# Earlier staging of the next head's HI weight in two half loads, plus a reordered start-up normalisation and last-head low-part order

A Trainium2 kernel in raw Bass, reviewed for correctness before it was run.

## The reference

~~~python
import math
import jax, jax.numpy as jnp
from jax import lax
import numpy as np
D_MODEL = 1024
BATCH = 1
SEQ = 512
DEPTH = 1
N_META = 16
BLOCK = 128
PAD = BLOCK - N_META
CHUNK = 64
HG_HEADS = D_MODEL // 128
HG_DK = 128
HG_DV = 128
HG_KDIM = HG_HEADS * HG_DK
HG_WIDTH = HG_HEADS * HG_DV
DA_HEADS = D_MODEL // 128
DA_D = 64
DA_WIDTH = DA_HEADS * 2 * DA_D
ROPE_DIM = DA_D // 4
ROPE_THETA = 500000.0
EPS = 1e-6
PROJ_SIZES = (HG_KDIM, HG_KDIM, HG_WIDTH, HG_WIDTH,
              DA_WIDTH, DA_WIDTH, DA_WIDTH, DA_WIDTH, D_MODEL, D_MODEL)
PROJ_WIDTH = sum(PROJ_SIZES)
kernel_name = "hgrn2_diffattn_gated_hybrid"
def rmsnorm(x, g):
    xf = x.astype(jnp.float32)
    y = xf * lax.rsqrt(jnp.mean(xf * xf, axis=-1, keepdims=True) + EPS)
    return (y * g.astype(jnp.float32)).astype(x.dtype)
def split_heads(a, n_heads):
    b, l, w = a.shape
    return a.reshape(b, l, n_heads, w // n_heads).transpose(0, 2, 1, 3)
def merge_heads(a):
    b, h, l, dh = a.shape
    return a.transpose(0, 2, 1, 3).reshape(b, l, h * dh)
def rope_partial(x, pos):
    half = ROPE_DIM // 2
    inv = ROPE_THETA ** (-jnp.arange(half, dtype=jnp.float32) * 2.0 / ROPE_DIM)
    ang = pos.astype(jnp.float32)[:, None] * inv[None, :]
    cos = jnp.cos(ang).astype(x.dtype)
    sin = jnp.sin(ang).astype(x.dtype)
    x1, x2, xp = x[..., :half], x[..., half:ROPE_DIM], x[..., ROPE_DIM:]
    return jnp.concatenate([x1 * cos - x2 * sin, x2 * cos + x1 * sin, xp], axis=-1)
def hgrn2_chunked(q, logf, k, v):
    B, H, L, DK = q.shape
    DV = v.shape[-1]
    n = L // CHUNK
    def to_chunks(a):
        return a.reshape(B, H, n, CHUNK, a.shape[-1]).transpose(2, 0, 1, 3, 4)
    causal = jnp.tril(jnp.ones((CHUNK, CHUNK), dtype=bool))[None, None, :, :, None]
    def step(S, inp):
        qb, gb, kb, vb = inp
        b = jnp.cumsum(gb, axis=2)
        rel = b[:, :, :, None, :] - b[:, :, None, :, :]
        dec = jnp.where(causal, jnp.exp(jnp.minimum(rel, 0.0)), 0.0)
        A = jnp.einsum('bhtd,bhsd,bhtsd->bhts', qb, kb, dec)
        o = (jnp.einsum('bhts,bhsv->bhtv', A, vb)
             + jnp.einsum('bhtd,bhdv->bhtv', qb * jnp.exp(b), S))
        bl = b[:, :, -1:, :]
        S_new = (jnp.exp(bl[:, :, 0, :])[..., None] * S
                 + jnp.einsum('bhsd,bhsv->bhdv', kb * jnp.exp(bl - b), vb))
        return S_new, o
    S0 = jnp.zeros((B, H, DK, DV), jnp.float32)
    _, oc = lax.scan(step, S0, (to_chunks(q), to_chunks(logf), to_chunks(k), to_chunks(v)))
    return oc.transpose(1, 2, 0, 3, 4).reshape(B, H, L, DV)
def diff_attention(q1, k1, q2, k2, v, lam):
    L = q1.shape[2]
    d = q1.shape[-1]
    n = L // BLOCK
    scale = d ** -0.5
    key_idx = jnp.arange(L)
    valid_key = key_idx >= PAD
    def block(i):
        s0 = i * BLOCK
        qb1 = lax.dynamic_slice_in_dim(q1, s0, BLOCK, axis=2)
        qb2 = lax.dynamic_slice_in_dim(q2, s0, BLOCK, axis=2)
        qidx = s0 + jnp.arange(BLOCK)
        mask = valid_key[None, :] & (key_idx[None, :] <= qidx[:, None])
        def probs(qb, kk):
            s = jnp.einsum('bhqd,bhkd->bhqk', qb, kk).astype(jnp.float32) * scale
            return jax.nn.softmax(jnp.where(mask, s, -1e30), axis=-1)
        p = probs(qb1, k1) - lam * probs(qb2, k2)
        return jnp.einsum('bhqk,bhkv->bhqv', p.astype(v.dtype), v)
    out = lax.map(block, jnp.arange(n))
    B, H = q1.shape[0], q1.shape[1]
    return out.transpose(1, 2, 0, 3, 4).reshape(B, H, L, v.shape[-1])
def setup_inputs(seed: int = 0) -> dict:
    key = jax.random.key(seed)
    ks = jax.random.split(key, 14)
    f32 = jnp.float32
    nrm = lambda k, shape, s: jax.random.normal(k, shape, f32) * s
    return {
        "x": nrm(ks[0], (BATCH, SEQ, D_MODEL), 1.0),
        "meta_tokens": nrm(ks[1], (N_META, D_MODEL), 1.0),
        "norm_g": 1.0 + nrm(ks[2], (DEPTH, D_MODEL), 0.02),
        "w_in": nrm(ks[3], (DEPTH, D_MODEL, PROJ_WIDTH), D_MODEL ** -0.5),
        "hg_lb_logits": nrm(ks[4], (DEPTH + 1, HG_KDIM), 0.5),
        "hg_norm_g": 1.0 + nrm(ks[5], (DEPTH, HG_DV), 0.02),
        "da_lambda": nrm(ks[6], (DEPTH, 4, DA_D), 0.1),
        "da_norm_g": 1.0 + nrm(ks[7], (DEPTH, 2 * DA_D), 0.02),
        "w_branch_a": nrm(ks[8], (DEPTH, HG_WIDTH, D_MODEL), HG_WIDTH ** -0.5),
        "w_branch_b": nrm(ks[9], (DEPTH, DA_WIDTH, D_MODEL), DA_WIDTH ** -0.5),
        "w_out": nrm(ks[10], (DEPTH, D_MODEL, D_MODEL), D_MODEL ** -0.5),
        "final_g": 1.0 + nrm(ks[11], (D_MODEL,), 0.02),
    }
def reference(x, meta_tokens, norm_g, w_in, hg_lb_logits, hg_norm_g, da_lambda,
              da_norm_g, w_branch_a, w_branch_b, w_out, final_g):
    B, S, D = x.shape
    dt = x.dtype
    h = jnp.concatenate([jnp.zeros((B, PAD, D), dt),
                         jnp.broadcast_to(meta_tokens.astype(dt)[None], (B, N_META, D)),
                         x], axis=1)
    Lp = h.shape[1]
    idx = jnp.arange(Lp)
    valid = idx >= PAD
    pos = jnp.maximum(idx - PAD, 0)
    offs = [int(o) for o in np.cumsum(PROJ_SIZES)[:-1]]
    lb_all = jnp.cumsum(jax.nn.softmax(hg_lb_logits.astype(jnp.float32), axis=0), axis=0)
    for l in range(DEPTH):
        u = rmsnorm(h, norm_g[l])
        proj = jnp.einsum('bld,de->ble', u, w_in[l])
        hq, hf, hi, hz, aq, ak, av, az, ga, gb = jnp.split(proj, offs, axis=-1)
        lb = lb_all[l]
        f = lb + (1.0 - lb) * jax.nn.sigmoid(hf.astype(jnp.float32))
        f = jnp.where(valid[None, :, None], f, 1.0)
        kA = 1.0 - f
        oA = hgrn2_chunked(split_heads(hq.astype(jnp.float32), HG_HEADS),
                           split_heads(jnp.log(f), HG_HEADS),
                           split_heads(kA, HG_HEADS),
                           split_heads(hi.astype(jnp.float32), HG_HEADS))
        oA = merge_heads(rmsnorm(oA.astype(dt), hg_norm_g[l]))
        yA = jnp.einsum('blw,wd->bld', oA * jax.nn.silu(hz), w_branch_a[l])
        lam_init = 0.8 - 0.6 * math.exp(-0.3 * l)
        lp = da_lambda[l].astype(jnp.float32)
        lam = jnp.exp(jnp.sum(lp[0] * lp[1])) - jnp.exp(jnp.sum(lp[2] * lp[3])) + lam_init
        qh = split_heads(aq, DA_HEADS)
        kh = split_heads(ak, DA_HEADS)
        vh = split_heads(av, DA_HEADS)
        q1 = rope_partial(qh[..., :DA_D], pos)
        q2 = rope_partial(qh[..., DA_D:], pos)
        k1 = rope_partial(kh[..., :DA_D], pos)
        k2 = rope_partial(kh[..., DA_D:], pos)
        oB = diff_attention(q1, k1, q2, k2, vh, lam)
        oB = merge_heads(rmsnorm(oB, da_norm_g[l]) * (1.0 - lam_init))
        yB = jnp.einsum('blw,wd->bld', oB * jax.nn.silu(az), w_branch_b[l])
        m = jax.nn.sigmoid(ga) * yA + jax.nn.sigmoid(gb) * yB
        h = h + jnp.einsum('bld,de->ble', m, w_out[l])
    out = rmsnorm(h, final_g)
    return out[:, PAD + N_META:, :]
_drawn_inputs = setup_inputs
def setup_inputs(seed=0):
    import zlib
    import numpy as np
    out = dict(_drawn_inputs(seed))
    spreads = {}
    factors = {'norm_g': 3.44, 'hg_norm_g': 8.0, 'da_norm_g': 8.0, 'final_g': 2.827}
    for name, (base, spread) in spreads.items():
        noise = np.random.default_rng([zlib.crc32(name.encode()), seed]).standard_normal(out[name].shape)
        drawn = base * np.exp(spread * noise) if base else spread * noise
        out[name] = __import__('jax').numpy.asarray(drawn.astype(out[name].dtype))
    for name, factor in factors.items():
        out[name] = (out[name] * factor).astype(out[name].dtype)
    return out
~~~

## The kernel before

This version passed the check below.

Parts that the change does not touch are left out, as marked.

~~~python
import numpy as np
import concourse.bass as bass
from concourse import mybir
F32 = mybir.dt.float32
F32R = mybir.dt.float32r
BF16 = mybir.dt.bfloat16
U8 = mybir.dt.uint8
ALU = mybir.AluOpType
ACT = mybir.ActivationFunctionType
AX = mybir.AxisListType
P = 128
D = 1024
SEQ = 512
META = 16
TOK = META + SEQ
KT = D // P
HEADS = D // P
CH = SEQ // P
NT = CH + 1
EPS = 1e-6
LAM_INIT = 0.2
DA_D = 64
SCALE = DA_D ** -0.5
ROPE_DIM = DA_D // 4
ROPE_THETA = 500000.0
NEG = -1e30
HUGE = 3e38
LEVELS = [1 << i for i in range(7)]
X_ORDER = (0, 1, CH, 2, 3)
HQ, HF, HI, HZ, AQ, AK, AV, AZ, GA, GB = (i * D for i in range(10))
UNIT = 1024
BLK = 512
SLOTS = 8
RAW = 2
UNITS = 4
COLS = (HI, HZ, AV, AZ)
PAIRS = ((HF, HQ), (AK, AQ))
PARTS = 7
PER_HEAD = 2 * UNITS + 2 * PARTS
HI_ORDER = (0, 3, 1, 2, 4, 5, 6)
BY_VECTOR = (0, 1, 2, 5, 6)
LOWS = len(BY_VECTOR)
GATE_LOWS = (0, 3, 1, 2, 4, 5, 6)
FIRST = 2 * UNITS
GATES = KT - 2
G0 = FIRST + PER_HEAD * HEADS
B0 = G0 + PARTS * GATES
ORDER = [(d, 0) for d in range(4)] + [(d, 1) for d in range(4)] + [(d, j) for d in range(4, KT) for j in range(2)]
BRANCH_UNITS = len(ORDER)
ALL_UNITS = BRANCH_UNITS + 8
Y_BANKS = ((3, 0, 1, 2), (4, 5, 6, 7))
OUT_BANKS = ((3, 4, 0, 5), (1, 6, 2, 7))
SLOTS_A_HEAD = 8 * UNITS + 4 * PARTS
HG_STEPS = ["l1", "l2", "l4", "l8", "l16", "l32", "l64", "keys", "values", "sums", "out", "turn"]
AT_STEPS = ["s0", "s1", "values", "t0", "s2", "a0", "t1", "a1", "t2", "s3", "a2", "t3", "a3", "turn"]
HG, AT = len(HG_STEPS), len(AT_STEPS)
HG_AT = dict(zip(HG_STEPS, (2, 7, 11, 14, 17, 20, 23, 26, 30, 33, 36, 42)))
AT_AT = dict(zip(AT_STEPS, (21, 21, 30, 33, 33, 36, 37, 40, 42, 44, 46, 51, 53, 59)))
# ... lines 59 to 80 left out
def build(nc, x, meta_tokens, norm_g, w_in, lb_logits, hg_norm_g, da_lambda, da_norm_g,
# ... lines 82 to 172 left out
    ps = nc.alloc_psum_tensor("ps", [P, 8, 512], F32)
    def bank(i):
        return ps[:, i, :]
    B_HG, B_S, B_T, B_A = 3, 4, 6, 7
    PAIR = ps[:, 0:2, 0:TOK // 2]
    def level_bank(e):
        return B_S + 1 if e in (2, 4) else B_HG
    sem = nc.alloc_semaphore
    ident_in, norm_in, meta_in, rows_ready, tables_in = (sem(n) for n in (
        "ident_in", "norm_in", "meta_in", "rows_ready", "tables_in"))
    x_loaded = [sem(f"x_loaded{i}") for i in range(CH)]
    xres_loaded = sem("xres_loaded")
    left_stored, right_stored = sem("left_stored"), sem("right_stored")
    w_loaded = [sem(f"w_loaded{i}") for i in range(2 * RAW)]
    slot_free = sem("slot_free")
    hi_ready, lo_ready, w_used = sem("hi_ready"), sem("lo_ready"), sem("w_used")
    hi_first, lo_first = sem("hi_first"), sem("lo_first")
    sums, pair_hi, pair_lo = sem("sums"), sem("pair_hi"), sem("pair_lo")
    early_loaded, late_loaded = sem("early_loaded"), sem("late_loaded")
    base_loaded = [sem(f"base_loaded{i}") for i in range(2)]
    s1_added, s3_added, adds_begun = sem("s1_added"), sem("s3_added"), sem("adds_begun")
    unit_neg, part_neg = sem("unit_neg"), sem("part_neg")
    unit_added = [sem(f"unit_added{i}") for i in range(3)]
    part_added = [sem(f"part_added{i}") for i in range(2)]
    p1_saved, p5_saved, comb, c11_taken, k_tanh, g_tanh = (sem(n) for n in ("p1_saved", "p5_saved", "comb", "c11_taken", "k_tanh", "g_tanh"))
    t1_sum, t3_sum, t_hi_ready, t_ready = sem("t1_sum"), sem("t3_sum"), sem("t_hi_ready"), sem("t_ready")
    t2_sum, t4_sum = sem("t2_sum"), sem("t4_sum")
    oahi_ready, oalo_ready = sem("oahi_ready"), sem("oalo_ready")
    v_pre, a_pre, g_pre, pe_pre = sem("v_pre"), sem("a_pre"), sem("g_pre"), sem("pe_pre")
    u_ready_hi, u_ready_lo = sem("u_ready_hi"), sem("u_ready_lo")
    x_squared, x_ms, x_rstd, x_normed, x_turned = (sem(n) for n in (
        "x_squared", "x_ms", "x_rstd", "x_normed", "x_turned"))
    sec_taken = sem("sec_taken")
    dve_own = sem("dve_own")
    k_ready, lvl_ready, lvl_taken = sem("k_ready"), sem("lvl_ready"), sem("lvl_taken")
    hg_done, at_done = sem("hg_done"), sem("at_done")
    ktok_ready, va_ready, st_ready = sem("ktok_ready"), sem("va_ready"), sem("st_ready")
    vb_ready = sem("vb_ready")
    rotated, rothi_ready = sem("rotated"), sem("rothi_ready")
# ... lines 212 to 217 left out
    o_done, o_taken, o_sq, o_half, o_gained, o_ms, o_rstd, y_left, y_right = (sem(n) for n in (
        "o_done", "o_taken", "o_sq", "o_half", "o_gained", "o_ms", "o_rstd", "y_left", "y_right"))
    def made(h, i):
        return FIRST + PER_HEAD * h + i + 1
    def blk(a, i):
        i %= SLOTS
        return a[:, i // 2, i % 2 * BLK:(i % 2 + 1) * BLK]
    def raw_at(r):
        return w_raw[:, r, :] if r < RAW else w_raw2[:, r - RAW, :]
    def sum_at(r):
        return (w_sum if r < RAW else w_sum2)[:, :]
    def part_src(r, j):
        return (raw_at(r)[:, 0:BLK], sum_at(r), raw_at(r + 1)[:, 0:BLK], raw_at(r)[:, BLK:],
                raw_at(r + 1)[:, BLK:], raw_at(r)[:, 0:BLK], raw_at(r)[:, BLK:])[j]
    def of_gates(q):
        return isinstance(q, int) and q >= 2 * HEADS
    def lows_before(q):
        return LOWS * 2 * HEADS + PARTS * (q - 2 * HEADS) if of_gates(q) else LOWS * q
    def bank_of(q, i):
        return bank(i + 3 if of_gates(q) and q % 2 == 0 else i)
    def low_done(q, j):
        if of_gates(q):
            return pair_lo, lows_before(q) + GATE_LOWS.index(j) + 1
        if j not in BY_VECTOR:
            return part_added[j - 3], 16 * q + 16
        return pair_lo, LOWS * q + BY_VECTOR.index(j) + 1
    def unit_hi(act, r, loads, slot, free, negate=False):
        act.wait_ge(w_loaded[r], 16 * loads)
        if free is not None:
            act.wait_ge(w_used, free)
        act.activation(w_hi[:, slot, :], raw_at(r), ACT.Copy).then_inc(hi_ready, 1)
        if negate:
            act.activation(w_lo[:, slot, :], raw_at(r), ACT.Copy, scale=-1.0).then_inc(unit_neg, 1)
    def unit_lo(eng, n, r, slot, ready):
        eng.wait_ge(hi_ready, n)
        eng.tensor_tensor(w_lo[:, slot, :], raw_at(r), w_hi[:, slot, :].bitcast(F32), ALU.subtract).then_inc(ready, 1)
    def half_hi(act, half, loads, free):
        act.wait_ge(w_loaded[0], 16 * loads)
        act.wait_ge(w_used, free)
        act.activation(blk(w_hi, half), w_raw[:, 0, half * BLK:(half + 1) * BLK], ACT.Copy)             .then_inc((hi_first, hi_ready)[half], 1)
    def half_lo(dve, half, ready):
        dve.wait_ge((hi_first, hi_ready)[half], ready)
        ins = dve.tensor_tensor(blk(w_lo, half), w_raw[:, 0, half * BLK:(half + 1) * BLK], blk(w_hi, half).bitcast(F32),
                                ALU.subtract)
        ins.then_inc((lo_first, lo_ready)[half], 1)
    def part_hi(act, q, j, r, loads, i, free):
        if j in (5, 6):
            act.wait_ge(sums, 2 * q + j - 4)
        elif j == 1:
            act.wait_ge(s1_added, 16 * q + 16)
        elif j == 2:
            act.wait_ge(s3_added, 16 * q + 16)
        elif j == 3 and of_gates(q) and q == 2 * HEADS:
            act.wait_ge(late_loaded, 16)
        else:
            act.wait_ge(w_loaded[r + 1 if j == 4 else r], 16 * loads)
        act.wait_ge(w_used, free)
        act.activation(blk(w_hi, i), part_src(r, j), ACT.Copy).then_inc(pair_hi, 1)
        if j not in BY_VECTOR and not of_gates(q):
            act.activation(blk(w_lo, i), part_src(r, j), ACT.Copy, scale=-1.0).then_inc(part_neg, 1)
    def part_lo(dve, q, j, r, i):
        dve.wait_ge(pair_hi, PARTS * q + HI_ORDER.index(j) + 1)
        dve.tensor_tensor(blk(w_lo, i), part_src(r, j), blk(w_hi, i).bitcast(F32), ALU.subtract).then_inc(pair_lo, 1)
    def sum_2(dve, q, r):
        dve.wait_ge(s1_added, 16 * q + 16)
        dve.wait_ge(s3_added, 16 * q + 16)
        dve.wait_ge(*low_done(q, 0))
        a_11 = raw_at(r)[:, 0:BLK]
        dve.tensor_tensor(a_11, sum_at(r), a_11, ALU.add).then_inc(sums, 1)
    def sum_4(dve, q, r):
        dve.wait_ge(*low_done(q, 3))
        dve.wait_ge(sums, 2 * q + 1)
        a_12 = raw_at(r)[:, BLK:]
        dve.tensor_tensor(a_12, raw_at(r)[:, 0:BLK], a_12, ALU.add).then_inc(sums, 1)
    def walk(t, at_e, *dims):
        return bass.AP(t.tensor, t.offset + at_e, [list(t.ap[0])] + [list(d) for d in dims])
    HALF = SEQ // 2
# ... lines 295 to 315 left out
    with block:
        @block.sync
        def _(sp):
            def load(r, src):
                sp.dma_start(raw_at(r), src.rearrange("u p n -> p (u n)")).then_inc(w_loaded[r], 16)
            def columns(h, col, r):
                load(r, w_in[bass.ds(h + col // P, 1), :, :])
            def half_block(h, col, r, half):
                cols = slice(half * BLK, (half + 1) * BLK)
                return sp.dma_start(raw_at(r)[:, cols],
                                    w_in[bass.ds(h + col // P, 1), :, cols].rearrange("u p n -> p (u n)"))
            def base_21(h, col, r):
                sp.dma_start(sum_at(r), w_in[bass.ds(h + col // P, 1), :, 0:BLK].rearrange("u p n -> p (u n)")) \
                    .then_inc(base_loaded[r // RAW], 16)
            def units_of_head(h):
                sp.wait_ge(lo_ready, UNITS + h + 1)
                sp.sem_inc(slot_free, 1)
                columns(h, AV, 0)
                sp.wait_ge(unit_added[0], 16 * h + 16)
                sp.sem_inc(slot_free, 1)
                columns(h, AZ, 1)
            def pair_of_head(h, r, h_next, cols):
                q = 2 * h + r
                if r == 0:
                    base_21(h_next, cols[1], 0)
                    sp.wait_ge(unit_added[1], 16 * h + 16)
                    sp.sem_inc(slot_free, 1)
                else:
                    sp.wait_ge(sums, 2 * q - 1)
                    sp.wait_ge(pair_lo, LOWS * (q - 1) + 3)
                    sp.sem_inc(slot_free, 1)
                    base_21(h_next, cols[1], 0)
                    sp.wait_ge(pair_lo, LOWS * q)
                    sp.sem_inc(slot_free, 1)
                columns(h_next, cols[0], 0)
                if r == 0:
                    sp.wait_ge(unit_added[2], 16 * h + 16)
                else:
                    sp.wait_ge(part_added[1], 16 * q)
                sp.sem_inc(slot_free, 1)
                columns(h_next, cols[1], 1)
            for i in range(CH):
                sp.dma_start(x_in[:, i, :], x[i * P:(i + 1) * P, :]).then_inc(x_loaded[i], 16)
                if i == 1:
                    columns(0, HF, 0)
            columns(0, HQ, 1)
            sp.dma_start(rows_in[0:2 * HEADS, :], lb_logits.rearrange("r (h p) -> (r h) p", p=P)) \
                .then_inc(rows_ready, 16)
            sp.dma_start(rows_in[2 * HEADS:2 * HEADS + 1, :], hg_norm_g).then_inc(rows_ready, 16)
            sp.dma_start(rows_in[2 * HEADS + 1:2 * HEADS + 2, :], da_norm_g).then_inc(rows_ready, 16)
            sp.dma_start(lam_in[:, :, :].rearrange("p r d -> p (r d)"),
                         da_lambda.rearrange("l r d -> l (r d)").to_broadcast([P, 4 * DA_D])) \
                .then_inc(tables_in, 16)
            sp.dma_start(masks[:, :, :, :], c_masks.rearrange("p e r i t -> p e r (i t)")).then_inc(tables_in, 16)
            sp.dma_start(rope[:, :, :], c_rope).then_inc(tables_in, 16)
            sp.dma_start(bias[:, :], c_bias).then_inc(tables_in, 16)
            sp.wait_ge(lo_ready, 1)
            columns(0, AK, 0)
            sp.wait_ge(lo_ready, 2)
            columns(0, AQ, 1)
            sp.wait_ge(lo_ready, 3)
            columns(0, HI, 0)
            sp.wait_ge(lo_ready, 4)
            columns(0, HZ, 1)
            with sp.Fori(0, HEADS - 1) as h:
                units_of_head(h)
                pair_of_head(h, 0, h + 1, PAIRS[0])
                pair_of_head(h, 1, h + 1, PAIRS[1])
                sp.wait_ge(pair_lo, LOWS * 2 * (h + 1))
                sp.sem_inc(slot_free, 1)
                columns(h + 1, HI, 0)
                sp.wait_ge(part_added[1], 32 * h + 32)
                sp.sem_inc(slot_free, 1)
                columns(h + 1, HZ, 1)
            units_of_head(HEADS - 1)
            pair_of_head(HEADS - 1, 0, 0, (GA, GB))
            pair_of_head(HEADS - 1, 1, 1, (GA, GB))
            for n in range(GATES):
                q, r = 2 * HEADS + n, n % 2 * RAW
                if n == 0:
                    sp.wait_ge(pair_lo, LOWS * (q - 1) + 3)
                    half_block(n + 2, GB, r + 1, 0).then_inc(early_loaded, 16)
                    sp.wait_ge(sums, 2 * q - 1)
                    base_21(n + 2, GB, r)
                    sp.wait_ge(pair_lo, LOWS * q - 1)
                    half_block(n + 2, GA, r, 0).then_inc(w_loaded[r], 16)
                    sp.wait_ge(part_added[1], 16 * q)
                    half_block(n + 2, GB, r + 1, 1).then_inc(w_loaded[r + 1], 16)
                    sp.wait_ge(pair_lo, LOWS * q)
                    half_block(n + 2, GA, r, 1).then_inc(late_loaded, 16)
                    continue
# ... lines 407 to 410 left out
                else:
                    sp.wait_ge(pair_lo, lows_before(q - 1))
                base_21(n + 2, GB, r)
                columns(n + 2, GB, r + 1)
# ... lines 415 to 417 left out
            for u, (d, j) in enumerate(ORDER):
                if u < 4:
                    q = 2 * HEADS + GATES - 2 + u // 2
                    sp.wait_ge(pair_lo, lows_before(q + 1))
                else:
                    sp.wait_ge(lo_ready, UNITS + HEADS + u - 3)
# ... lines 424 to 438 left out
        def _(pool):
# ... lines 440 to 448 left out
            def add_unit(h, n, r, slot):
                pool.wait_ge(unit_neg, 3 * h + n + 1)
                pool.sem_inc(adds_begun, 1)
                pool.dma_start(w_lo[:, slot, :], raw_at(r), accum_op=ALU.add).then_inc(unit_added[n], 16)
            def add_s3(q, r, loads):
                pool.wait_ge(w_loaded[r], 16 * loads)
                if of_gates(q) and q == 2 * HEADS:
                    pool.wait_ge(early_loaded, 16)
                else:
                    pool.wait_ge(w_loaded[r + 1], 16 * loads)
                pool.sem_inc(adds_begun, 1)
                pool.dma_start(raw_at(r + 1)[:, 0:BLK], raw_at(r)[:, 0:BLK], accum_op=ALU.add).then_inc(s3_added, 16)
            def add_s1(q, r, loads):
                bases = q + 1
                if isinstance(q, int) and q >= 2 * HEADS:
                    bases = 2 * HEADS + (q - 2 * HEADS) // 2 + 1 if r == 0 else (q - 2 * HEADS) // 2 + 1
                pool.wait_ge(base_loaded[r // RAW], 16 * bases)
                pool.wait_ge(w_loaded[r + 1], 16 * loads)
                pool.sem_inc(adds_begun, 1)
                pool.dma_start(sum_at(r), raw_at(r + 1)[:, BLK:], accum_op=ALU.add).then_inc(s1_added, 16)
            def add_part(q, j, r, i):
                pool.wait_ge(part_neg, 2 * q + j - 2)
                pool.sem_inc(adds_begun, 1)
                pool.dma_start(blk(w_lo, i), part_src(r, j), accum_op=ALU.add).then_inc(part_added[j - 3], 16)
            def rstd_pow(n):
                pool.wait_ge(ms_ready, n)
                pool.tensor_tensor(rstd[:, 0:CH], ms[:, 0:CH], half_neg[:, 0:CH], ALU.pow).then_inc(rstd_ready, 1)
            def head(h, last):
                def low(r, j):
# ... lines 478 to 509 left out
            for t in range(CH):
                pool.wait_ge(o_ms, t + 1)
                pool.tensor_tensor(rstd[:, t:t + 1], ms[:, t:t + 1], half_neg[:, 0:1], ALU.pow).then_inc(o_rstd, 1)
        @block.tensor
        def _(pe):
            def three(dst, w, rhs, start, stop):
                pe.matmul(dst, w[0], rhs[0], start=start, stop=False, skip_group_check=True)
                pe.matmul(dst, w[0], rhs[1], start=False, stop=False, skip_group_check=True)
                return pe.matmul(dst, w[1], rhs[0], start=False, stop=stop, skip_group_check=True)
            def turn_x(n):
                i = X_ORDER[n]
                pe.wait_ge(x_normed, n + 1)
                if i == CH:
                    pe.wait_ge(v_pre, 1)
                elif n > 2:
                    pe.wait_ge(u_ready_lo, n - 2)
                for k in range(KT):
                    if i == CH:
                        t = pe.transpose(bank(3)[:, k * META:(k + 1) * META], x_in[0:META, CH, k * P:(k + 1) * P],
                                         ident[0:META, 0:META])
                    else:
                        t = pe.transpose(bank(4 + 2 * (i % 2) + k // 4)[:, (k % 4) * P:(k % 4 + 1) * P],
                                         x_in[:, i, k * P:(k + 1) * P], ident[:, :])
                t.then_inc(x_turned, 1)
            def recurrent_out(s, b):
                if s == 1:
                    t = bank(2)[:, b * HALF:(b + 1) * HALF]
                else:
                    t = ps[:, b, b * META:META + HALF]
                return t.rearrange("p (c t) -> p c t", t=P) if b else t
            def recurrent_in(s, b, k):
# ... lines 541 to 561 left out
            def unit(h, j, k):
# ... lines 563 to 576 left out
                section(4 + j, j, [k], 10 * h + 8)
            def part(q, j, half, i, lo_done, meta):
                from_ = 0 if meta else META
                if half == 0:
# ... lines 581 to 601 left out
            def pair_part(h, r, step, last_head):
# ... lines 603 to 615 left out
                if r == 0 and step in (2, 4, 8, 10):
                    pe.wait_ge(t_ready, (2, 4, 8, 10).index(step) + 1)
                part(q, j, step % 2, 2 * UNITS + PARTS * r + j, low_done(q, j), not last_head)
            def half_section(s, half):
# ... lines 620 to 825 left out
            for t in range(CH):
                for c in range(4):
                    if t == 0:
                        pe.wait_ge(lo_ready, UNITS + HEADS + BRANCH_UNITS + 4 + c + 1)
                    last = project(1, c, t)
                last.then_inc(o_done, 1)
        @block.scalar
        def _(act):
            act.dma_start(ident[:, :], c_ident).then_inc(ident_in, 16)
            act.dma_start(g_in[:, :], norm_g.to_broadcast([P, D])).then_inc(norm_in, 16)
            act.dma_start(x_in[0:META, CH, :], meta_tokens).then_inc(meta_in, 16)
            act.wait_ge(g_pre, 1)
            act.activation(warm, half_neg, ACT.Square)
            act.sem_inc(og_ready, 2)
            act.sem_inc(hg_done, HG)
            act.sem_inc(at_done, AT)
            act.sem_inc(gate_ready, 2)
            def square_x(n):
                i = X_ORDER[n]
                m = P if i < CH else META
                act.wait_ge(*((x_loaded[i], 16) if i < CH else (meta_in, 16)))
                if n > 0:
                    act.wait_ge(x_squared, n)
                act.activation(x_sq[0:m, :], x_in[0:m, i, :], ACT.Square, accum_out=ss[0:m, i:i + 1]) \
                    .then_inc(x_squared, 1)
            def turned_x(n):
                i = X_ORDER[n]
                act.wait_ge(x_turned, n + 1)
                if i == CH:
                    act.activation(uT_hi[:, :, 0:META], bank(3)[:, 0:KT * META].rearrange("p (k t) -> p k t", k=KT),
                                   ACT.Copy).then_inc(u_ready_hi, 1)
                    return
                for g in range(2):
                    ins = act.activation(uT_hi[:, 4 * g:4 * g + 4, META + i * P:META + (i + 1) * P],
                                         bank(4 + 2 * (i % 2) + g).rearrange("p (k t) -> p k t", k=4), ACT.Copy)
                ins.then_inc(u_ready_hi, 1)
            square_x(0)
            square_x(1)
# ... lines 864 to 880 left out
            def first_take(s):
# ... lines 882 to 894 left out
                elif s == 2:
                    act.activation(pair(kT[:, :]), PAIR, ACT.Copy).then_inc(sec_taken, 1)
                    act.wait_ge(sec_taken, 3)
                    act.sem_inc(c11_taken, 1)
                else:
                    act.activation(qT[:, :], bank(2), ACT.Copy).then_inc(sec_taken, 1)
                    act.wait_ge(sec_taken, 4)
                    act.sem_inc(comb, 1)
            def take(h, s):
                act.wait_ge(w_used, made(h, 2 * (s - 4) + 1))
                if s == 4:
                    act.wait_ge(hg_done, hg(h - 1, "values"))
                    act.activation(vT_a[:, 0:META], ps[:, 0, 0:META], ACT.Copy)
                    act.activation(pair(vT_a[:, META:]), ps[:, 0:2, META:META + HALF], ACT.Copy).then_inc(sec_taken, 1)
                elif s == 6:
                    act.wait_ge(at_done, atn(h - 1, "t0"))
                    act.activation(pair(vT_b[:, :]), PAIR, ACT.Copy).then_inc(sec_taken, 1)
                else:
                    act.wait_ge(gate_ready, 2 * h + (2 if s == 5 else 3))
                    act.activation(th_z[:, :], bank(2), ACT.Tanh, scale=0.5).then_inc(th_ready, 1)
            def t_high(i, sum_, n):
                act.wait_ge(sum_, n)
                act.activation(t_hi[:, i, :, :], t_raw[:, i, :, :], ACT.Copy).then_inc(t_hi_ready, 1)
            act.wait_ge(g_pre, 5)
            unit_hi(act, 1, 2, 2, None)
# ... lines 920 to 927 left out
            def save_p1(q, used):
                act.wait_ge(w_used, used)
                act.wait_ge(comb, 10 + 5 * q)
                act.activation(p16[:, :], bank_of(q, 0)[:, META:META + HALF], ACT.Copy).then_inc(p1_saved, 1)
            def save_p5(q, used):
                act.wait_ge(w_used, used)
                act.activation(p75[:, :], bank_of(q, 2)[:, 0:HALF], ACT.Copy).then_inc(p5_saved, 1)
            def gate_11(d, q, used):
                act.wait_ge(w_used, used)
# ... lines 937 to 954 left out
            def probs_out(h, b):
# ... lines 956 to 959 left out
                act.activation(pT[0:META, CH, :], bank(B_T if b < CH - 1 else B_A)[0:META, 3 * P:], ACT.Copy) \
                    .then_inc(pT_ready, 1)
            def values_out(h, b, v, done, step, ready):
                act.wait_ge(done, step)
                act.activation(v[:, 0:CH, :].rearrange("p c d -> p (c d)"), bank(b), ACT.Copy).then_inc(ready, 1)
            def rotated_hi(h, n):
                act.wait_ge(rotated, 2 * h + n + 1)
                act.activation((kT_hi, qT_hi)[n][:, :], (kT, qT)[n][:, :], ACT.Copy).then_inc(rothi_ready, 1)
            def part_of_head(h, r, j):
                part_hi(act, 2 * h + r, j, 0, UNITS * h + 5 + r, 2 * UNITS + PARTS * r + j, made(h, PARTS * r + j))
            def head(h, last):
                def c_11(r):
                    act.wait_ge(w_used, made(h, 2 * UNITS + PARTS * r + 3))
                    if last:
                        gate_11(r, 2 * h + r, made(h, 2 * UNITS + PARTS * r + 3))
# ... lines 975 to 1025 left out
                p_1(1)
                p_5(1)
                parts(1, 6)
                if last:
                    gate_rest(0, 2 * h)
                else:
                    act.wait_ge(comb, 10 + 10 * h + 5)
                    act.activation(kk[:, META + HALF:], kk[:, META + HALF:], ACT.Tanh, scale=0.5).then_inc(k_tanh, 1)
                probs_out(h, 3)
                if last:
                    gate_hi(0, 0)
                square(h, 1, B_A, at_done, atn(h, "a3"))
                c_11(1)
                if last:
                    gate_hi(0, 3, 1)
                else:
                    half_hi(act, 0, UNITS * h + 7, made(h, 16))
                    half_hi(act, 1, UNITS * h + 7, made(h, 17))
                    unit_hi(act, 1, UNITS * h + 7, 1, made(h, 19), True)
            def gate_hi(n, *js):
                r = n % 2 * RAW
                loads = 35 + n // 2 if r == 0 else 1 + n // 2
                for j in js:
                    part_hi(act, 2 * HEADS + n, j, r, loads, 6 + PARTS * n + j, G0 + PARTS * n + j + 1 - SLOTS)
            head(0, False)
            with act.Fori(0, HEADS - 2) as i:
# ... lines 1052 to 1058 left out
            def split_hi(branch, e):
                hi, full = ((oa_hi, oa), (ob_hi, ob))[branch]
                act.activation(hi[:, 2 * e:2 * e + 2, :], full[:, 2 * e:2 * e + 2, :], ACT.Copy).then_inc(oahi_ready, 1)
            for n in range(GATES):
                q, at_n = 2 * HEADS + n, G0 + PARTS * n
# ... lines 1064 to 1091 left out
            def merge_hi(d):
                act.wait_ge(m_sum, d + 1)
                act.activation(m_hi[:, d, :], t_m[:, 0, :], ACT.Copy, scale=0.5).then_inc(mhi_ready, 1)
            for u, (d, j) in enumerate(ORDER):
                branch_hi(u + 4)
# ... lines 1097 to 1119 left out
        def _(dve):
            own = [0]
            def pre(ins):
                own[0] += 1
                ins.then_inc(v_pre, 1)
                return own[0]
            def norm_x(n):
                i = X_ORDER[n]
                m = P if i < CH else META
                dve.wait_ge(x_rstd, n + 1)
                if n == 0:
                    dve.wait_ge(norm_in, 16)
                dve.scalar_tensor_tensor(x_in[0:m, i, :], x_in[0:m, i, :], rstd[0:m, i:i + 1], g_in[0:m, :],
                                         ALU.mult, ALU.mult).then_inc(x_normed, 1)
            def mean_x(n):
                i = X_ORDER[n]
                m = P if i < CH else META
                dve.wait_ge(x_squared, n + 1)
                dve.tensor_scalar(ms[0:m, i:i + 1], ss[0:m, i:i + 1], 1.0 / D, EPS, ALU.mult, ALU.add) \
                    .then_inc(x_ms, 1)
            def turned_x(n):
                i = X_ORDER[n]
                dve.wait_ge(u_ready_hi, n + 1)
                if i == CH:
                    dve.tensor_tensor(uT_lo[:, :, 0:META], bank(3)[:, 0:KT * META].rearrange("p (k t) -> p k t", k=KT),
                                      uT_hi[:, :, 0:META].bitcast(F32), ALU.subtract).then_inc(u_ready_lo, 1)
                    return
                for g in range(2):
                    lo, hi = (a[:, 4 * g:4 * g + 4, META + i * P:META + (i + 1) * P] for a in (uT_lo, uT_hi))
                    ins = dve.tensor_tensor(lo, bank(4 + 2 * (i % 2) + g).rearrange("p (k t) -> p k t", k=4),
                                            hi.bitcast(F32), ALU.subtract)
                ins.then_inc(u_ready_lo, 1)
            mean_x(0)
            mean_x(1)
            norm_x(0)
            norm_x(1)
            mean_x(2)
            norm_x(2)
            turned_x(0)
            mean_x(3)
            dve.wait_ge(pe_pre, 1)
            pre(dve.tensor_copy(lbt, bank(3)[:, 256:256 + 2 * HEADS + 2]))
            turned_x(1)
            norm_x(3)
            unit_lo(dve, 1, 0, 3, lo_ready)
            turned_x(2)
            mean_x(4)
            norm_x(4)
            turned_x(3)
            unit_lo(dve, 2, 1, 0, lo_ready)
            turned_x(4)
            unit_lo(dve, 3, 0, 1, lo_ready)
            dve.wait_ge(tables_in, 64)
# ... lines 1173 to 1215 left out
            OWN = 60
# ... lines 1217 to 1230 left out
            first = [0]
            def first_mark(ins):
                first[0] += 1
                ins.then_inc(dve_own, 1)
            def first_chain(ins):
                first_mark(ins)
                dve.wait_ge(dve_own, first[0])
# ... lines 1238 to 1284 left out
            def add_halves(dst, left, op):
# ... lines 1286 to 1288 left out
                dve.tensor_tensor(dst, left, right, op).then_inc(comb, 1)
            def gate_low(n, *js):
                for j in js:
                    part_lo(dve, 2 * HEADS + n, j, n % 2 * RAW, 6 + PARTS * n + j)
            def head(h, last):
                count = [0]
                def chained():
                    dve.wait_ge(dve_own, OWN * (h + 1) + count[0])
                def mark(ins):
                    count[0] += 1
                    ins.then_inc(dve_own, 1)
                def chain(ins):
                    mark(ins)
                    chained()
# ... lines 1303 to 1316 left out
                def out_22(r):
# ... lines 1318 to 1321 left out
                    comb_22(2 * h + r, dst)
                def out_12(r):
                    if last:
                        dst = gates_at(r)[0][:, HALF:]
# ... lines 1326 to 1337 left out
                def next_level(m):
                    chained()
                    if m > 1:
                        dve.wait_ge(lvl_taken, 7 * h + LEVELS.index(m))
                    dve.wait_ge(hg_done, hg(h, f"l{m}"))
                    n = HALF // m
# ... lines 1344 to 1390 left out
                def norm(branch, b):
                    dve.wait_ge(rstd_ready, 2 * h + branch + 1)
                    r = rstd[:, 0:CH].rearrange("p (c a) -> p c a", a=1).to_broadcast([P, CH, P])
                    dve.tensor_tensor(on[:, :, :], bank(b).rearrange("p (c d) -> p c d", c=CH), r,
                                      ALU.mult).then_inc(on_ready, 1)
                def gated(branch):
                    dve.wait_ge(*((hg_done, hg(h, "turn")) if branch == 0 else (at_done, atn(h, "turn"))))
                    out_h = (oa, ob)[branch][:, bass.ds(h, 1), :].rearrange("p a t -> p (a t)")
# ... lines 1399 to 1417 left out
                def masked(b):
# ... lines 1419 to 1432 left out
                    for comp in range(2):
                        at_nb = 2 * (b % 2) + comp
                        ins = dve.tensor_tensor_reduce(
                            e[comp][:, at_k:n], bank(B_S + comp)[:, s_from(b):s_from(b) + m], bias[:, SEQ - m:], -SCALE, first[comp],
                            ALU.add, ALU.min, nb[:, at_nb:at_nb + 1])
                    ins.then_inc(nb_ready, 1)
                def probs(b):
                    n = n_keys(b)
# ... lines 1441 to 1484 left out
                gate(1)
                dve.wait_ge(hg_done, hg(h, "sums"))
                chain(dve.tensor_copy(st[:, 0, :], bank(B_HG)[:, 0:P]))
                for c in range(CH - 1):
# ... lines 1489 to 1492 left out
                    else:
                        ins.then_inc(st_ready, 1)
                low(0, 5, 6)
                masked(2)
# ... lines 1497 to 1507 left out
                masked(3)
                out_12(0)
                low(1, 2)
                sum_2(dve, 2 * h + 1, 0)
                probs(3)
                sum_4(dve, 2 * h + 1, 0)
                low(1, 5)
                low(1, 6)
                sum_75(1)
                if not last:
                    opening(h + 1, mark, chain)
                if last:
                    gate_low(0, 0)
                norm_sum(1)
                if not last:
                    half_lo(dve, 0, h + 1)
                norm(1, B_A)
                if not last:
                    half_lo(dve, 1, UNITS * h + UNITS + 5)
                if last:
                    gate_low(0, 3, 1, 2)
                sum_16(1)
                out_21(1)
                out_22(1)
                gated(1)
                out_12(1)
                assert count[0] <= OWN, count
                if count[0] < OWN:
                    dve.sem_inc(dve_own, OWN - count[0])
            head(0, False)
            with dve.Fori(0, HEADS - 2) as i:
                head(i + 1, False)
            head(HEADS - 1, True)
            sum_2(dve, 2 * HEADS, 0)
            gate_low(0, 4)
            comb_75(2 * HEADS, G0 + 3)
            gate_low(0, 5)
            sum_4(dve, 2 * HEADS, 0)
            def branch_lo(u):
# ... lines 1547 to 1596 left out
            def merge(d):
# ... lines 1598 to 1600 left out
                for b in range(2):
                    if b == 1:
                        dve.wait_ge(w_used, B0 + 2 * ORDER.index((d, 1)) + 2)
                    else:
                        dve.wait_ge(w_used, B0 + 2 * ORDER.index((d, 0)) + 2)
                    dve.scalar_tensor_tensor(t_m[:, b, :], gates_at(d)[b], 1.0, bank(Y_BANKS[b][d % 4]),
                                             ALU.add, ALU.mult).then_inc(y_taken, 1)
# ... lines 1608 to 1651 left out
_INS = ["x", "meta_tokens", "norm_g", "w_in", "hg_lb_logits", "hg_norm_g", "da_lambda", "da_norm_g",
        "w_branch_a", "w_branch_b", "w_out", "final_g"]
def kernel(**inputs):
# ... lines 1655 to 1664 left out
    for name, a in laid.items():
        arrays[f"in_{name}"] = a
        args.append(nc.dram_tensor(f"in_{name}", a.shape, mybir.dt.from_np(a.dtype), kind="ExternalInput").ap())
    args.append(nc.dram_tensor("out_0", (1, SEQ, D), F32, kind="ExternalOutput").ap())
# ... lines 1669 to 1672 left out
~~~

## The change

The change shortens three waits in a hand-synchronised Strassen–Winograd projection pipeline. The next head's HI unit is now fetched as two 512-column halves: the first goes into `w_sum` as soon as its last sum has been read, the second into the left half of raw buffer 0, so splitting into high and low parts starts earlier. At start-up the first token tile is normalised in two halves, so the tensor engine can begin transposing after the first, and the gain vector is fetched on the sync queue right after the first tile. In the last head the vector engine produces the first gate's low parts in the order 0, 1, 2, 3 and moves the final gated product behind them.

~~~diff
--- before.py
+++ after.py
@@ -183,8 +183,9 @@
     x_loaded = [sem(f"x_loaded{i}") for i in range(CH)]
     xres_loaded = sem("xres_loaded")
     left_stored, right_stored = sem("left_stored"), sem("right_stored")
     w_loaded = [sem(f"w_loaded{i}") for i in range(2 * RAW)]
+    half_loaded = sem("half_loaded")
     slot_free = sem("slot_free")
     hi_ready, lo_ready, w_used = sem("hi_ready"), sem("lo_ready"), sem("w_used")
     hi_first, lo_first = sem("hi_first"), sem("lo_first")
     sums, pair_hi, pair_lo = sem("sums"), sem("pair_hi"), sem("pair_lo")
@@ -198,8 +199,9 @@
     t1_sum, t3_sum, t_hi_ready, t_ready = sem("t1_sum"), sem("t3_sum"), sem("t_hi_ready"), sem("t_ready")
     t2_sum, t4_sum = sem("t2_sum"), sem("t4_sum")
     oahi_ready, oalo_ready = sem("oahi_ready"), sem("oalo_ready")
     v_pre, a_pre, g_pre, pe_pre = sem("v_pre"), sem("a_pre"), sem("g_pre"), sem("pe_pre")
+    x_half = sem("x_half")
     u_ready_hi, u_ready_lo = sem("u_ready_hi"), sem("u_ready_lo")
     x_squared, x_ms, x_rstd, x_normed, x_turned = (sem(n) for n in (
         "x_squared", "x_ms", "x_rstd", "x_normed", "x_turned"))
     sec_taken = sem("sec_taken")
@@ -236,9 +238,9 @@
     def bank_of(q, i):
         return bank(i + 3 if of_gates(q) and q % 2 == 0 else i)
     def low_done(q, j):
         if of_gates(q):
-            return pair_lo, lows_before(q) + GATE_LOWS.index(j) + 1
+            return pair_lo, lows_before(q) + (j if q == 2 * HEADS else GATE_LOWS.index(j)) + 1
         if j not in BY_VECTOR:
             return part_added[j - 3], 16 * q + 16
         return pair_lo, LOWS * q + BY_VECTOR.index(j) + 1
     def unit_hi(act, r, loads, slot, free, negate=False):
@@ -250,15 +252,17 @@
             act.activation(w_lo[:, slot, :], raw_at(r), ACT.Copy, scale=-1.0).then_inc(unit_neg, 1)
     def unit_lo(eng, n, r, slot, ready):
         eng.wait_ge(hi_ready, n)
         eng.tensor_tensor(w_lo[:, slot, :], raw_at(r), w_hi[:, slot, :].bitcast(F32), ALU.subtract).then_inc(ready, 1)
+    def half_src(half):
+        return (w_sum, w_raw[:, 0, 0:BLK])[half][:, :]
     def half_hi(act, half, loads, free):
-        act.wait_ge(w_loaded[0], 16 * loads)
+        act.wait_ge((half_loaded, w_loaded[0])[half], 16 * loads)
         act.wait_ge(w_used, free)
-        act.activation(blk(w_hi, half), w_raw[:, 0, half * BLK:(half + 1) * BLK], ACT.Copy)             .then_inc((hi_first, hi_ready)[half], 1)
+        act.activation(blk(w_hi, half), half_src(half), ACT.Copy)             .then_inc((hi_first, hi_ready)[half], 1)
     def half_lo(dve, half, ready):
         dve.wait_ge((hi_first, hi_ready)[half], ready)
-        ins = dve.tensor_tensor(blk(w_lo, half), w_raw[:, 0, half * BLK:(half + 1) * BLK], blk(w_hi, half).bitcast(F32),
+        ins = dve.tensor_tensor(blk(w_lo, half), half_src(half), blk(w_hi, half).bitcast(F32),
                                 ALU.subtract)
         ins.then_inc((lo_first, lo_ready)[half], 1)
     def part_hi(act, q, j, r, loads, i, free):
         if j in (5, 6):
@@ -323,8 +327,11 @@
             def half_block(h, col, r, half):
                 cols = slice(half * BLK, (half + 1) * BLK)
                 return sp.dma_start(raw_at(r)[:, cols],
                                     w_in[bass.ds(h + col // P, 1), :, cols].rearrange("u p n -> p (u n)"))
+            def half_columns(h, col, half):
+                return sp.dma_start(half_src(half), w_in[bass.ds(h + col // P, 1), :, half * BLK:(half + 1) * BLK]
+                                    .rearrange("u p n -> p (u n)"))
             def base_21(h, col, r):
                 sp.dma_start(sum_at(r), w_in[bass.ds(h + col // P, 1), :, 0:BLK].rearrange("u p n -> p (u n)")) \
                     .then_inc(base_loaded[r // RAW], 16)
             def units_of_head(h):
@@ -355,9 +362,11 @@
                 sp.sem_inc(slot_free, 1)
                 columns(h_next, cols[1], 1)
             for i in range(CH):
                 sp.dma_start(x_in[:, i, :], x[i * P:(i + 1) * P, :]).then_inc(x_loaded[i], 16)
-                if i == 1:
+                if i == 0:
+                    sp.dma_start(g_in[:, :], norm_g.to_broadcast([P, D])).then_inc(norm_in, 16)
+                elif i == 1:
                     columns(0, HF, 0)
             columns(0, HQ, 1)
             sp.dma_start(rows_in[0:2 * HEADS, :], lb_logits.rearrange("r (h p) -> (r h) p", p=P)) \
                 .then_inc(rows_ready, 16)
@@ -380,11 +389,14 @@
             with sp.Fori(0, HEADS - 1) as h:
                 units_of_head(h)
                 pair_of_head(h, 0, h + 1, PAIRS[0])
                 pair_of_head(h, 1, h + 1, PAIRS[1])
-                sp.wait_ge(pair_lo, LOWS * 2 * (h + 1))
+                sp.wait_ge(sums, 4 * h + 3)
                 sp.sem_inc(slot_free, 1)
-                columns(h + 1, HI, 0)
+                half_columns(h + 1, HI, 0).then_inc(half_loaded, 16)
+                sp.wait_ge(pair_lo, LOWS * 2 * (h + 1) - 1)
+                sp.sem_inc(slot_free, 1)
+                half_columns(h + 1, HI, 1).then_inc(w_loaded[0], 16)
                 sp.wait_ge(part_added[1], 32 * h + 32)
                 sp.sem_inc(slot_free, 1)
                 columns(h + 1, HZ, 1)
             units_of_head(HEADS - 1)
@@ -517,9 +529,12 @@
                 pe.matmul(dst, w[0], rhs[1], start=False, stop=False, skip_group_check=True)
                 return pe.matmul(dst, w[1], rhs[0], start=False, stop=stop, skip_group_check=True)
             def turn_x(n):
                 i = X_ORDER[n]
-                pe.wait_ge(x_normed, n + 1)
+                if n == 0:
+                    pe.wait_ge(x_half, 1)
+                else:
+                    pe.wait_ge(x_normed, n + 1)
                 if i == CH:
                     pe.wait_ge(v_pre, 1)
                 elif n > 2:
                     pe.wait_ge(u_ready_lo, n - 2)
@@ -527,8 +542,10 @@
                     if i == CH:
                         t = pe.transpose(bank(3)[:, k * META:(k + 1) * META], x_in[0:META, CH, k * P:(k + 1) * P],
                                          ident[0:META, 0:META])
                     else:
+                        if (n, k) == (0, KT // 2):
+                            pe.wait_ge(x_normed, 1)
                         t = pe.transpose(bank(4 + 2 * (i % 2) + k // 4)[:, (k % 4) * P:(k % 4 + 1) * P],
                                          x_in[:, i, k * P:(k + 1) * P], ident[:, :])
                 t.then_inc(x_turned, 1)
             def recurrent_out(s, b):
@@ -831,9 +848,8 @@
                 last.then_inc(o_done, 1)
         @block.scalar
         def _(act):
             act.dma_start(ident[:, :], c_ident).then_inc(ident_in, 16)
-            act.dma_start(g_in[:, :], norm_g.to_broadcast([P, D])).then_inc(norm_in, 16)
             act.dma_start(x_in[0:META, CH, :], meta_tokens).then_inc(meta_in, 16)
             act.wait_ge(g_pre, 1)
             act.activation(warm, half_neg, ACT.Square)
             act.sem_inc(og_ready, 2)
@@ -1031,16 +1047,17 @@
                 else:
                     act.wait_ge(comb, 10 + 10 * h + 5)
                     act.activation(kk[:, META + HALF:], kk[:, META + HALF:], ACT.Tanh, scale=0.5).then_inc(k_tanh, 1)
                 probs_out(h, 3)
+                if not last:
+                    half_hi(act, 0, h + 1, made(h, 16))
                 if last:
                     gate_hi(0, 0)
                 square(h, 1, B_A, at_done, atn(h, "a3"))
                 c_11(1)
                 if last:
                     gate_hi(0, 3, 1)
                 else:
-                    half_hi(act, 0, UNITS * h + 7, made(h, 16))
                     half_hi(act, 1, UNITS * h + 7, made(h, 17))
                     unit_hi(act, 1, UNITS * h + 7, 1, made(h, 19), True)
             def gate_hi(n, *js):
                 r = n % 2 * RAW
@@ -1128,8 +1145,13 @@
                 m = P if i < CH else META
                 dve.wait_ge(x_rstd, n + 1)
                 if n == 0:
                     dve.wait_ge(norm_in, 16)
+                    for half, ready in enumerate((x_half, x_normed)):
+                        part = x_in[:, i, 512 * half:512 * (half + 1)]
+                        dve.scalar_tensor_tensor(part, part, rstd[:, i:i + 1], g_in[:, 512 * half:512 * (half + 1)],
+                                                 ALU.mult, ALU.mult).then_inc(ready, 1)
+                    return
                 dve.scalar_tensor_tensor(x_in[0:m, i, :], x_in[0:m, i, :], rstd[0:m, i:i + 1], g_in[0:m, :],
                                          ALU.mult, ALU.mult).then_inc(x_normed, 1)
             def mean_x(n):
                 i = X_ORDER[n]
@@ -1149,19 +1171,19 @@
                     ins = dve.tensor_tensor(lo, bank(4 + 2 * (i % 2) + g).rearrange("p (k t) -> p k t", k=4),
                                             hi.bitcast(F32), ALU.subtract)
                 ins.then_inc(u_ready_lo, 1)
             mean_x(0)
+            norm_x(0)
             mean_x(1)
-            norm_x(0)
             norm_x(1)
             mean_x(2)
-            norm_x(2)
             turned_x(0)
             mean_x(3)
+            norm_x(2)
+            norm_x(3)
             dve.wait_ge(pe_pre, 1)
             pre(dve.tensor_copy(lbt, bank(3)[:, 256:256 + 2 * HEADS + 2]))
             turned_x(1)
-            norm_x(3)
             unit_lo(dve, 1, 0, 3, lo_ready)
             turned_x(2)
             mean_x(4)
             norm_x(4)
@@ -1517,21 +1539,25 @@
                 if not last:
                     opening(h + 1, mark, chain)
                 if last:
                     gate_low(0, 0)
+                if not last:
+                    half_lo(dve, 0, h + 1)
                 norm_sum(1)
                 if not last:
-                    half_lo(dve, 0, h + 1)
+                    half_lo(dve, 1, UNITS * h + UNITS + 5)
                 norm(1, B_A)
-                if not last:
-                    half_lo(dve, 1, UNITS * h + UNITS + 5)
-                if last:
-                    gate_low(0, 3, 1, 2)
                 sum_16(1)
                 out_21(1)
                 out_22(1)
-                gated(1)
-                out_12(1)
+                if last:
+                    gate_low(0, 1, 2)
+                    out_12(1)
+                    gate_low(0, 3)
+                    gated(1)
+                else:
+                    gated(1)
+                    out_12(1)
                 assert count[0] <= OWN, count
                 if count[0] < OWN:
                     dve.sem_inc(dve_own, OWN - count[0])
             head(0, False)
~~~

## The check

The check is the build for the chip, then a run in the instruction-level simulator with its race detector on. The run must end, and the outputs must be finite and agree with the reference within bounds. The ways it can end:

A. it passes
B. a data race: two accesses to the same memory (SBUF, PSUM or DRAM) that nothing orders, a PSUM bank conflict among them
C. a semaphore race: a wait that different increments can meet, or an increment or clear that is not ordered with a wait and can change what the wait sees
D. deadlock or hang: instructions wait on each other for ever, whether the build finds the cycle, the simulator stops, or the run times out
E. NaN or inf turns up in an output or on the way
F. wrong values: finite, but they differ from the reference by more than the check allows
G. a read of memory that was never written or still holds another tile's data, or an access out of bounds
H. the build refuses the kernel: no space, an operand or instruction that the hardware rules do not allow, or a check of the builder such as low-precision accumulation
I. the chip stops the program with an error

## The review, before the run

**`w_sum` as landing buffer (largest risk).** SP writes it after `sp.wait_ge(sums, 4 * h + 3)`.
- For q = 2h+1, `sum_2` raises `sums` to 2q+1 = 4h+3, the right count. Earlier users are the `base_21` load, the `s1` accumulate DMA, `part_hi` j=1, `part_lo` j=1 and `sum_2`.
- `sum_2` waits for `s1_added`. DVE runs `low(1, 2)` just before it, and j=1 precedes j=2 in `BY_VECTOR`. All are ordered before the load.
- The next writer is `base_21` in `pair_of_head(h+1, 0)`. It has no wait of its own, but `units_of_head(h+1)` first waits `lo_ready >= UNITS + h + 2`.
- The prelude gives 5 and each head adds one, so that count comes from this head's `half_lo(1)`. It follows `half_lo(0)` on DVE. The old code relied on the same in-order completion.

**Left half of raw 0.** SP waits `LOWS * 2 * (h + 1) - 1` = 5q+4, which is low 5 of q = 2h+1.
- `sum_4` and `add_s3` also read these bytes, and both finish earlier.
- Low 6 reads only the right half. The next full write, AV, waits for `half_lo(1)`, which DVE issues after `low(1, 6)`.
- The HZ load into raw 1 never needed low 6. Its readers are covered by `part_added[1]` and the earlier lows.

**Counts.**
- `w_loaded[0]` still gains four loads per head: 3 + 4(h+1) = 4h+7, as waited. The gate count of 35 stands.
- `half_loaded` gains 16 per head, waited at 16(h+1). Only one such load is in flight.
- `hi_first` and `lo_first` still gain one per head. `slot_free` gains one more increment, and no visible code waits on it.

**Deadlock in a normal head.**
- ACT's earlier `half_hi(0)` needs `made(h, 16)`, `sums`, and the SP load. None depends on the later `square` or `c_11(1)`.
- DVE's `half_lo(1)` now precedes `norm(1, B_A)` and needs `c_11(1)`, hence `made(h, 18)`. The old `half_lo(0)` needed `c_11(1)` before `norm` as well. The `turn` that consumes `norm` sits at slot 59.

**Last head.**
- `low_done` for q=16 uses j directly: 81, 82, 83, 84. DVE emits 0, then 1 and 2, then 3, then 4 and 5, which matches.
- `part_lo` uses `HI_ORDER`, and ACT still issues 0, 3, 1. Hi 2 was already needed before `out_12(1)`.
- `sum_16(1)` no longer sits behind gate hi 2, so the ordering after `c_11(1)` implied by that is lost. `sum_16` likely reads a bank that PE may refill only after `c11_taken`, which keeps ACT and DVE apart.
- `gated(1)` now follows `out_12(1)`, so the final `comb` no longer implies it. Gate 0 uses banks 3 to 5; attention's transpose and output banks are 6 and 7. A conflict would need `turn` to land in 3 to 5, which the bank plan makes unlikely. This deserves the least trust, because the PE waits are not shown.

**Start-up.**
- `turn_x(0)` waits `x_half` for k 0–3, which read columns 0–511, then `x_normed` 1 at k=4. DVE's second half writes other bytes.
- `x_normed` still rises in n order.
- `norm_x(0)` before `mean_x(1)` needs the pool to produce `x_rstd` per tile, as `x_rstd, n + 1` implies.
- `mean_x(3)` before `norm_x(2)` is safe. Only `turn_x(2)` needs that norm, and it also waits for `v_pre`, which came after `mean_x(3)` before too.
- Bank 3 is still guarded by `pe_pre` and `v_pre`. Banks 4–7 are guarded by `u_ready_lo`.
- `g_in` is still guarded by `norm_in` 16.

**Shapes, numerics, build.** Both `half_src` views are [128, 512], taken from buffers already used the same way. The arithmetic is unchanged. Two semaphores and no SBUF are added.

Chances: A 85%, B 5%, C 1%, D 4%, E 1%, F 2%, G 1%, H 1%, I 0%.

Forecast: A

## The result

The version passed the check. It also gave the right result on a Trainium2 chip.

## Which parts matter

Each of these was run through the same check:

- the change without its part at lines 359 to 521 (from `if i == 1:`) of the kernel before: deadlocked ("DeadlockException: Deadlock detected! / simulate(): machine quiescent with 57 timeline(s) still parked — deadlock: /   core 0 I-129: parked on SemWait { wait: SyncWait { sync_type: semaphore, id: 119, ant_name: Some("lo_ready"), wait_mode: sem_ge_imm, wait_value: Some(1), wait_reg: None }, receive_overhead_ns: 0 }")
- the change without its part at lines 531 to 1035 (from `t = pe.transpose(bank(4 + 2 * (i % 2) + k // 4)[:, (k % 4) * P:(k % 4 `) of the kernel before: failed with a data race ("RaceCondition: Single-core race (core 0) / WRITE(g_in_58) without proper synchronization with prior op WRITE(g_in_58) that updates norm_in to 16, but this WRITE only waited on norm_in >= 0. Both are SDMA packets (numbered per (queue, engine) ring, over the whole run, in the order their producers registered them): prior is packets on HWDGE queue of SP (qSPDynamicHW) engines 0,1,2,3,4,5,6,7,8,9,10,11,12,13,14,15 (#1 on engine 0); current is packets on HWDGE queue of Activation (qActDynamicHW) engines 0,1,2,3,4,5,6,7,8,9,10,11,12,13,14,15 (#1 on engine 0): ")

## Why

The two runs with a part left out decide one thing only: the move of the `g_in` load. The rest is read from the code and agrees with the pass of the whole.

**The gain load.** `g_in` needs a load, and two loads would need an order between them.
- Without lines 359 to 521, ACT's load is gone and SP's is not there, so nothing raises `norm_in`.
- On DVE, `dve.wait_ge(norm_in, 16)` in `norm_x(0)` stands before `unit_lo(dve, 1, 0, 3, lo_ready)`. `lo_ready` therefore never reaches 1, and `sp.wait_ge(lo_ready, 1)`, which follows SP's first loads, never passes. The message shows a wait for `lo_ready` 1.
- Without lines 531 to 1035, both queues load `g_in`. The detector reports the ACT write against the SP write, since neither waits for the other.

Both runs stop at start-up and so hide the other edits in those parts. Nothing was run with only the `(n, k) == (0, KT // 2)` wait, the half loads or the `half_hi` move taken out.

**First HI half into `w_sum`.** SP waits `sp.wait_ge(sums, 4 * h + 3)`.
- Each pair adds two to `sums`, so for q = 2h+1 this value is the end of `sum_2`, which reads `w_sum` last.
- `sum_2` itself waits `s1_added`, and low part 1 counts before low part 2, which DVE issues ahead of it as `low(1, 2)`.
- A wait for 4h+2 would have let the load overwrite a sum still to be read (not run).
- The next writer, `base_21` of head h+1, comes after `lo_ready` UNITS + h + 2, raised by this head's `half_lo(1)`.

**Second half into raw 0.** The wait is 10h+9 on `pair_lo`. The lows before q = 2h+1 number 10h+5, and the fourth low of the pair is part 5, the last reader of the left half. Before it on DVE, `sum_4` waited for part 3's accumulate. Part 6 reads only the right half.

**Counts.** The first half has its own `half_loaded`, 16 per head, against 16(h+1). `w_loaded[0]` still gains four loads per head, so `UNITS * h + 7` and the gate count 35 hold. Counting both halves on `w_loaded[0]` would have shifted every later count on that semaphore (not run).

**No cycle in a normal head.** ACT's `half_hi(act, 0, h + 1, made(h, 16))` needs `sum_2`, which DVE issues before `probs(3)`. DVE's `half_lo(1)` before `norm(1, B_A)` needs `c_11(1)`, hence `made(h, 18)`. That is part 3 of r = 1, at PE slots 52 and 53, while `turn` is at 59.

**Last head.** DVE now emits gate 0's lows as 0, 1, 2, 3, and `low_done` for q = 16 gives 81, 82, 83, 84. With the old `GATE_LOWS` index, part 3 would be given 82, which in the new order is the count of part 1 (not run).

**Start-up.** PE reads columns 0 to 511 after `x_half`, and the rest after `pe.wait_ge(x_normed, 1)`. `x_normed` still rises once per tile. `norm_x(0)` ahead of `mean_x(1)` works only if `x_rstd` reaches 1 without the second mean; the code that raises it is not shown. The passing run shows that it does.

What orders `gated(1)` and `sum_16(1)` against the PE's later bank writes is not pinned down here. The pass shows only that no conflict arose.

## On a chip

The chip run gave the right result, but one run does not cover every arrival time of the loads. By the Trainium skill's page "DMA: Bandwidth & Descriptors", two DMAs in flight on one semaphore can satisfy a wait early. By the code, the two HI halves, which can be in flight together, use `half_loaded` and `w_loaded[0]` separately.

## The review in hindsight

The forecast was right. The deciding steps were the counts: `sums` 4h+3 as the end of the last `w_sum` reader, 5q+4 as low part 5, four `w_loaded[0]` loads per head, and 81 to 84 for gate 0's lows.

Two places were thinner. For the gain vector the review says only "`g_in` is still guarded by `norm_in` 16". It does not say that the ACT load had to go when the SP load came. The two runs left out other edits too, but their messages fit each half of that move failing alone, one as a deadlock and one as a race. The diff shows both halves, so the conclusion was sound.

On `gated(1)` and `sum_16(1)` the review argued from the likely bank plan, not from a wait. It marked `gated(1)` as the place deserving least trust. The pass agrees, but does not supply the missing ordering.

## What to carry to other kernels

When a load moves from one queue to another, check that the old one is gone and the new one is there: with neither, the waiter stays parked for ever, and with both, the two writes race unless something orders them. When a load is split into two that can be in flight together, give each its own semaphore, as the Trainium skill's DMA page advises, and recount every later wait. A run with several edits left out together tells only about the one that fails first.
